# A change to a kernel

A Trainium2 kernel in Tile for eight cores. Each change is traced through the code before it is run; then its result is given, and at the end why.

## The inputs

From the reference program:

~~~python
D_MODEL = 1024
BATCH = 1
SEQ = 512
DEPTH = 1
MLA_HEADS = 8
MLA_Q_RANK = 384
MLA_KV_RANK = 256
MLA_NOPE = 64
MLA_ROPE = 32
MLA_V = 64
ROPE_BASE = 10000.0
DIFF_HEADS = 4
DIFF_D = 64
IN_SPLITS = (MLA_Q_RANK, MLA_KV_RANK, MLA_ROPE,
             2 * DIFF_HEADS * DIFF_D, 2 * DIFF_HEADS * DIFF_D, DIFF_HEADS * 2 * DIFF_D)
IN_WIDTH = sum(IN_SPLITS)
IN_OFFSETS = tuple(int(v) for v in np.cumsum(IN_SPLITS)[:-1])
REL_BUCKETS = 32
REL_MAX_DIST = 128
MEM_LEN = 256
MEM_HEADS = 4
MEM_HEAD_DIM = D_MODEL // MEM_HEADS
D_FF = 2816
Q_BLOCK = 128
ALPHA = (2.0 * DEPTH) ** 0.25
BETA = (8.0 * DEPTH) ** -0.25
LN_EPS = 1e-5
RMS_EPS = 1e-6
kernel_name = "hybrid_mla_diffattn_macaron_deepnorm"
~~~

The reference program's inputs, by name, type and shape, before any split over the cores:

~~~text
x: bfloat16 [1, 512, 1024]
mem: bfloat16 [1, 256, 1024]
rel_bias: bfloat16 [32, 8]
ffn1_w1: bfloat16 [1, 1024, 2816]
ffn1_w3: bfloat16 [1, 1024, 2816]
ffn1_w2: bfloat16 [1, 2816, 1024]
ln1_g: bfloat16 [1, 1024]
ln1_b: bfloat16 [1, 1024]
w_in: bfloat16 [1, 1024, 2208]
q_norm_g: bfloat16 [1, 384]
kv_norm_g: bfloat16 [1, 256]
w_q_b: bfloat16 [1, 384, 768]
w_kv_b: bfloat16 [1, 256, 1024]
lam_q1: bfloat16 [1, 64]
lam_k1: bfloat16 [1, 64]
lam_q2: bfloat16 [1, 64]
lam_k2: bfloat16 [1, 64]
diff_norm_g: bfloat16 [1, 128]
w_gate: bfloat16 [1, 1024, 2048]
b_gate: bfloat16 [1, 2048]
w_up_mla: bfloat16 [1, 512, 1024]
w_up_diff: bfloat16 [1, 512, 1024]
w_o: bfloat16 [1, 1024, 1024]
ln2_g: bfloat16 [1, 1024]
ln2_b: bfloat16 [1, 1024]
mem_w_q: bfloat16 [1, 1024, 1024]
mem_w_kv: bfloat16 [1, 1024, 2048]
mem_w_o: bfloat16 [1, 1024, 1024]
ln3_g: bfloat16 [1, 1024]
ln3_b: bfloat16 [1, 1024]
ffn2_w1: bfloat16 [1, 1024, 2816]
ffn2_w3: bfloat16 [1, 1024, 2816]
ffn2_w2: bfloat16 [1, 2816, 1024]
ln4_g: bfloat16 [1, 1024]
ln4_b: bfloat16 [1, 1024]
~~~

## The kernel

This version passes the check below. Parts that the changes do not touch are left out, as marked.

~~~python
import math
import numpy as np
import concourse.bass as bass
from concourse import mybir
BF = mybir.dt.bfloat16
F16 = mybir.dt.float16
F32 = mybir.dt.float32
ALU = mybir.AluOpType
ACTF = mybir.ActivationFunctionType
AX = mybir.AxisListType
GROUPS = [list(range(8))]
SHARD = ("core_a", "core_b", "hbm")
# ... lines 13 to 35 left out
    same = (p[:, None] % 64 == p[None, :] % 64).astype(np.float32)
# ... lines 37 to 57 left out
def kernel(tc, ins, outs):
    nc = tc.nc
    out = outs[0]
    pe, dve, act, pool_e, sp = nc.tensor, nc.vector, nc.scalar, nc.gpsimd, nc.sync
    squares, ropeq, ropek, onehot, par = _tables()
    c_sq = nc.inline_tensor(squares, name="c_squares")
    c_rq = nc.inline_tensor(ropeq, name="c_ropeq")
# ... lines 65 to 67 left out
    pid = sp.partition_id()
    def gate(dmas, after):
        for d in dmas:
            tc.add_manual_dep(d.ins, after.ins.name,
                              mybir.DependencyInfo(mybir.DependencyClass.Sync, mybir.DependencyReason.DATA), reason="prefetch window")
# ... lines 73 to 77 left out
    ):
        def st(name, shape, dt, tag=None):
            return sb.tile(shape, dt, name=name, tag=tag or name)
        def pt(name, shape, bank, dt=F32):
            return ps.tile(shape, dt, name=name, tag=f"bank{bank}")
        def kk(j):
            return j // 2 + 4 * (j % 2)
# ... lines 85 to 96 left out
        sp.dma_start(out=sqf[:, 0:128], in_=c_sq[:, 0:128])
# ... lines 98 to 103 left out
        sp.dma_start(out=w2a[:, 0:2, :], in_=v2[0:256, :].rearrange("(k p) d -> p k d", p=128))
        sp.dma_start(out=w2a[0:96, 2, :], in_=v2[256:352, :])
        ohb = st("ohb", [33, 640], BF, tag="th0")
        pool_e.dma_start(out=ohb[:], in_=c_oh[:, :])
        relb = st("relb", [33, 1], BF)
        pool_e.memset(relb[:], NEG)
        pool_e.dma_start(out=relb[0:32, :], in_=ins["rel_bias"][:, :])
        pool_e.dma_start(out=sqf[:, 128:384], in_=c_sq[:, 128:384])
        jmb = st("jmb", [128, 256], BF)
        pool_e.dma_start(out=jmb[:], in_=c_sq[:, 384:640])
        gvec = st("gvec", [54, 128], BF)
        row = 0
        grow = {}
        for nm in ("ln1_g", "ln1_b", "ln2_g", "ln2_b", "ln3_g", "ln3_b", "q_norm_g", "kv_norm_g", "diff_norm_g"):
            n = ins[nm].shape[1] // 128
            pool_e.dma_start(out=gvec[row:row + n, :], in_=ins[nm][0].rearrange("(k p) -> k p", p=128))
            grow[nm] = row
            row += n
        lamv = st("lamv", [128, 4, 64], BF)
        for i, nm in enumerate(("lam_q1", "lam_k1", "lam_q2", "lam_k2")):
            pool_e.dma_start(out=lamv[:, i, :], in_=ins[nm][0:1, :].broadcast_to([128, 64]))
        mems = st("mems", [128, 2, 1024], BF, tag="wA")
        sp.dma_start(out=mems[:], in_=ins["mem"][0].rearrange("(t p) d -> p t d", p=128))
        wmk = st("wmk", [128, 8, 128], BF, tag="r1")
        wmv = st("wmv", [128, 8, 128], BF, tag="r2")
        wmkv_v = ins["mem_w_kv"][0].rearrange("(k p) f -> p k f", p=128)
        sp.dma_start(out=wmk[:], in_=wmkv_v[:, :, bass.ds(pid * 128, 128)])
        sp.dma_start(out=wmv[:], in_=wmkv_v[:, :, bass.ds(pid * 128 + 1024, 128)])
# ... lines 132 to 135 left out
        def bias_table():
            for i in range(2):
                gps = pt(f"gps{i}", [1, 320], 6 + i)
                pe.matmul(gps[:], lhsT=relb[:], rhs=ohb[:, i * 320:(i + 1) * 320], start=True, stop=True)
                dve.tensor_copy(gsb[:, i * 320:(i + 1) * 320], gps[:])
            sp.dma_start(out=gdr[:], in_=gsb[:])
            base_loads()
        xown = st("xown", [128, 512], BF)
        x_rows = ins["x"][0, bass.ds(pid * 64, 64), :]
        winc = st("winc", [128, 8, 672], BF)
        win_v = ins["w_in"][0].rearrange("(k p) f -> p k f", p=128)
        wqk = st("wqk", [128, 8, 128], BF)
        wvd = st("wvd", [128, 8, 128], BF)
        wqb = st("wqb", [128, 3, 96], BF)
        wkvb = st("wkvb", [128, 2, 128], BF)
        rqt = st("rqt", [128, 512], F32)
        rkt = st("rkt", [128, 64], F32)
        part = st("part", [128, 2], F32)
        def base_loads():
            sp.dma_start(out=xown[0:64, :], in_=x_rows[:, 0:512])
            sp.dma_start(out=xown[64:128, :], in_=x_rows[:, 512:1024])
# ... lines 157 to 168 stand in the diff
        def bulk(out_ap, in_ap, after=None):
            d = sp.dma_start(out=out_ap, in_=in_ap)
            if len(paced) >= 3:
                gate([d], paced[-3])
            if after is not None:
                gate([d], after)
            paced.append(d)
        def bulk_sq(name, v, tag, after=None):
            w = st(name, [128, 8, 1024], BF, tag=tag)
            for k in range(8):
                bulk(w[:, k, :], v[:, k, :], after)
            return w
        idb = st("idb", [128, 128], BF)
        dve.tensor_copy(idb[:], sqf[:, 0:128])
        idh = st("idh", [128, 128], F16)
        dve.tensor_copy(idh[:], sqf[:, 0:128])
# ... lines 185 to 187 left out
        dve.tensor_scalar(out=alh[:, 0, :], in0=sqf[:, 0:128], scalar1=a_hi, scalar2=None, op0=ALU.mult)
        dve.tensor_scalar(out=alh[:, 1, :], in0=sqf[:, 0:128], scalar1=a_lo, scalar2=None, op0=ALU.mult)
        avg = sqf[:, 128:256]
        dif = sqf[:, 256:384]
        wps = pt("wps", [128, 512], 0)
# ... lines 193 to 195 left out
        pool_e.memset(bg[:], 0.0)
        pool_e.dma_start(out=bg[0:1, :], in_=ins["b_gate"][0:1, :])
        ones1 = st("ones1", [128, 64], BF)
        pool_e.memset(ones1[:], 0.0)
        pool_e.memset(ones1[0:1, :], 1.0)
        onesd = st("onesd", [128, 128], BF)
        pool_e.memset(onesd[:], 1.0 / 128)
        onesh = st("onesh", [128, 128], F16)
        pool_e.memset(onesh[:], 1.0)
# ... lines 205 to 209 left out
        def x_chunk(k):
            tp = pt(f"xtp{k}", [128, 4, 128], 6 + k % 2, BF)
# ... lines 212 to 222 left out
        def ffn(rhs, w13, w2, nm, cc, sems, rcv, before=None):
            hp = [[pt(f"{nm}h{m}{i}", [128, 512], 2 * m + i) for i in range(2)] for m in range(3)]
            for ks in (range(0, 4), range(4, 8)):
                order = [(k, m) for k in ks for m in range(3)] if ks[0] == 0 else [(k, m) for m in range(3) for k in ks]
                for k, m in order:
                    if before is not None:
                        before(k, m)
                    o, n = MS[m]
                    for i in range(2):
                        pe.matmul(hp[m][i][0:n, :], lhsT=w13[:, k if nm == "f1" else kk(k), i, o:o + n], rhs=rhs(k),
                                  start=k == 0, stop=k == 7)
            aT = st(nm + "aT", [128, 3, 512], BF, tag="aT")
            sl = st(nm + "sl", [128, 3, 512], BF, tag="sl")
            for m in range(3):
                n = MS[m][1]
                act.activation(sl[0:n, m, :], hp[m][0][0:n, :], ACTF.Silu)
                dve.tensor_tensor(out=aT[0:n, m, :], in0=hp[m][1][0:n, :], in1=sl[0:n, m, :], op=ALU.mult)
            outs_ = []
            for q, (c0, w) in enumerate(PIECES):
                snd = st(f"{nm}snd{q}", [128, 8, w], BF, tag=f"snd{q}")
                per = 512 // w
                for g in range(0, 8 // per, 2):
                    ops = [pt(f"{nm}o{q}{g + e}", [128, per, w], (6, 7)[e] if q == 2 else (2, 3)[e] if q == 1 else (6, 7, 0, 1)[g + e]) for e in range(2)]
                    for ms in ((0, 1), (2,)):
                        for e, op in enumerate(ops):
                            for s in range(per):
                                t0 = (per * (g + e) + s) * 64
                                for m in ms:
                                    n = MS[m][1]
                                    for h in range(2):
                                        pe.matmul(op[h * 64:(h + 1) * 64, s, :], lhsT=aT[0:n, m, t0:t0 + 64],
                                                  rhs=w2[0:n, m, h * 512 + c0:h * 512 + c0 + w],
                                                  start=m == 0 and s == 0, stop=m == 2, skip_group_check=True)
                    for e, op in enumerate(ops):
                        dst = snd[:, per * (g + e):per * (g + e + 1), :]
                        if e == 0:
                            act.activation(dst, op[:], ACTF.Copy, scale=0.5)
                        else:
                            dve.tensor_scalar(out=dst, in0=op[:], scalar1=0.5, scalar2=None, op0=ALU.mult)
# ... lines 262 to 268 stand in the diff
                wps = pt(f"wps{warm_count[0]}", [128, 512], 0)
# ... lines 270 to 299 stand in the diff
            tps = [pt(nm + f"tp{i}", [128, 2, 128], 6 + i, F16) for i in range(2)]
            hT = st(nm + "hT", [128, 8, 64], F16)
            for b in range(4):
                pe.transpose(tps[b // 2][:, b % 2, :], xh[:, b * 128:(b + 1) * 128], idh[:])
            for b in range(4):
                for h in range(2):
                    k = b + 4 * h
                    j = 2 * b + h
                    src = tps[b // 2][:, b % 2, h * 64:(h + 1) * 64]
                    g = gT[:, gi + k:gi + k + 1]
                    bb = gT[:, bi + k:bi + k + 1]
                    if b < 2:
                        dve.tensor_scalar(out=hT[:, j, :], in0=src, scalar1=g, scalar2=bb, op0=ALU.mult, op1=ALU.add)
                    else:
                        act.activation(hT[:, j, :], src, ACTF.Identity, bias=bb, scale=g)
            return hT
        def residual(yt, hT):
            for q in range(2):
                for b in (2 * q, 2 * q + 1):
                    for a in range(2):
                        for h in range(2):
                            pe.matmul(yt[q][h * 64:(h + 1) * 64, (b % 2) * 128:(b % 2) * 128 + 128],
                                      lhsT=hT[:, 2 * b + h, :], rhs=alh[:, a, :],
                                      start=b % 2 == 0 and a == 0, stop=False, skip_group_check=True)
        def reduce8(yt, rcv):
            for q, (c0, w) in enumerate(PIECES):
                for r in range(8):
                    pe.matmul(yt[c0 // 256][:, c0 % 256:c0 % 256 + w], lhsT=idb[:], rhs=rcv[q][:, r, :], start=False, stop=r == 7, skip_group_check=True)
# ... lines 328 to 331 left out
        def side():
            gtp = pt("gtp", [128, 54], 7, BF)
            pe.transpose(gtp[:], gvec[:], idb[0:54, 0:54])
            dve.tensor_copy(gT[:], gtp[:])
            dve.tensor_scalar(out=dgs[:], in0=gT[:, grow["diff_norm_g"]:grow["diff_norm_g"] + 1], scalar1=0.8, scalar2=None, op0=ALU.mult)
            dve.tensor_tensor(out=lt[:, 0, :], in0=lamv[:, 0, :], in1=lamv[:, 1, :], op=ALU.mult)
            dve.tensor_tensor(out=lt[:, 1, :], in0=lamv[:, 2, :], in1=lamv[:, 3, :], op=ALU.mult)
            dve.tensor_reduce(out=ls[:], in_=lt[:], op=ALU.add, axis=AX.X)
        def x_ahead(k, m):
            if (k, m) == (3, 2):
                bias_table()
            if (k, m) == (4, 2):
                side()
            if m != 0:
                return
            for c in ((0, 1) if k == 0 else (k + 1, k + 2) if k in (1, 3, 5) else ()):
# ... lines 348 to 362 stand in the diff
            mkb = jmb[:, 128:256]
            y1 = [pt(f"y1{q}", [128, 256], 4 + q)[:] for q in range(2)]
            for q in range(2):
                for a in range(2):
                    pe.matmul(y1[q], lhsT=alh[:, a, :], rhs=xown[:, q * 256:(q + 1) * 256], start=a == 0, stop=False, skip_group_check=True)
            mT = st("mT", [128, 8, 256], BF, tag="wg0")
            for t in range(2):
                tp = pt(f"mtp{t}", [128, 8, 128], 0 + t, BF)
                for k in range(8):
                    pe.transpose(tp[:, k, :], mems[:, t, k * 128:(k + 1) * 128], idb[:])
                if t == 0:
                    dve.tensor_copy(mT[:, :, t * 128:(t + 1) * 128], tp[:])
# ... lines 375 to 397 stand in the diff
            cpb = pt("cpb", [128, 384], 3)
            for j in range(8):
                pe.matmul(cpa[0:64, 0:384], lhsT=h1T[:, j, :], rhs=winc[:, kk(j), 0:384], start=j == 0, stop=j == 7)
                pe.matmul(cpb[64:128, 0:288], lhsT=h1T[:, j, :], rhs=winc[:, kk(j), 384:672], start=j == 0, stop=j == 7)
            scr = st("scr", [128, 384], BF)
            ss = st("ss", [128, 1], F32)
            act.activation(scr[0:64, :], cpa[0:64, :], ACTF.Square, scale=384 ** -0.5, accum_out=ss[0:64, :])
            cn = st("cn", [128, 384], F16)
            dve.memset(cn[64:128, 256:320], 0.0)
            kr1 = st("kr1", [128, 32], F32)
            kr2 = st("kr2", [128, 32], F32)
            dve.tensor_tensor(out=kr1[64:128, :], in0=cpb[64:128, 256:288], in1=rkt[64:128, 0:32], op=ALU.mult)
            dve.tensor_tensor(out=kr2[64:128, 0:16], in0=cpb[64:128, 272:288], in1=rkt[64:128, 32:48], op=ALU.mult)
            dve.tensor_tensor(out=kr2[64:128, 16:32], in0=cpb[64:128, 256:272], in1=rkt[64:128, 48:64], op=ALU.mult)
# ... lines 412 to 436 stand in the diff
            cT = st("cT", [128, 384], F16)
            dve.tensor_copy(cT[:], ctp[:].rearrange("p a b -> p (a b)"))
            inc = cc.remote_dma_broadcast_einops(cA[:].rearrange("p r j t -> p r (j t)"), cT[:],
                                                 remote_sem=cc.sems[5], repeat="R p f -> S p R f")
            c_sent = cc.last_trigger
            cc.wait_inc(cc.sems[5], inc, acquire=[cA[:]])
            inc = cc.remote_dma_broadcast_einops(kvA[:], mkv[:], remote_sem=cc.sems[6], repeat="R p f -> S p R f")
            cc.wait_inc(cc.sems[6], inc, acquire=[kvA[:]])
        wq = st("wq", [128, 3, 128], F16)
        wk = st("wk", [128, 2, 128], F16)
        for b in range(3):
            g = gT[:, grow["q_norm_g"] + b:grow["q_norm_g"] + b + 1]
            pool_e.tensor_scalar(out=wq[:, b, 0:96], in0=wqb[:, b, :], scalar1=g, scalar2=None, op0=ALU.mult)
            pool_e.tensor_scalar(out=wq[:, b, 96:112], in0=wqb[:, b, 80:96], scalar1=g, scalar2=None, op0=ALU.mult)
            pool_e.tensor_scalar(out=wq[:, b, 112:128], in0=wqb[:, b, 64:80], scalar1=g, scalar2=None, op0=ALU.mult)
        for b in range(2):
            g = gT[:, grow["kv_norm_g"] + b:grow["kv_norm_g"] + b + 1]
            pool_e.tensor_scalar(out=wk[:, b, :], in0=wkvb[:, b, :], scalar1=g, scalar2=None, op0=ALU.mult)
        wu = st("wu", [128, 8, 1024], BF, tag="wA")
        for i, nm in enumerate(("w_up_mla", "w_up_diff")):
            v = ins[nm][0].rearrange("(k p) f -> p k f", p=128)
            for k in range(4):
                bulk(wu[:, 4 * i + k, :], v[:, k, :], c_sent)
        sq_v = {nm: ins[nm][0].rearrange("(k p) f -> p k f", p=128) for nm in ("w_o", "mem_w_q", "mem_w_o")}
        wo = bulk_sq("wo", sq_v["w_o"], "wB")
        wmq = bulk_sq("wmq", sq_v["mem_w_q"], "wg1")
        w13b, w2b, vs, v2 = ffn_tiles("ffn2")
        def load_ffn2():
            for i in range(2):
                for k0 in range(0, 8, 2):
                    bulk(w13b[:, k0:k0 + 2, i, :], vs[i][:, k0:k0 + 2, :])
            bulk(w2b[:, 0:2, :], v2[0:256, :].rearrange("(k p) d -> p k d", p=128))
            bulk(w2b[0:96, 2, :], v2[256:352, :])
        g4 = st("g4", [128, 2, 512], BF)
# ... lines 471 to 484 stand in the diff
                n = self.n
                self.m = st(self.nm + "nm", [128, 1], F32, tag=f"nm{self.idx % 2}")
                dve.tensor_reduce(out=self.m[:], in_=self.s[:, 0:n], op=ALU.max, axis=AX.X, negate=True)
            def soft(self):
                n = self.n
# ... lines 490 to 503 stand in the diff
                    act.copy(self.pT[:, 0:self.n], self.tp[:, 0:self.n])
                else:
                    dve.tensor_copy(self.pT[:, 0:self.n], self.tp[:, 0:self.n])
            def out(self):
                i = self.i
                op = pt(self.nm + "o", [128, 128], self.obank)
                for b in range(i + 1):
# ... lines 511 to 517 stand in the diff
            pe.matmul(qps[0:64, :], lhsT=wqk[:, kk(j), 0:64], rhs=hAj(j), start=j == 0, stop=j == 7)
            pe.matmul(kps[64:128, :], lhsT=wqk[:, kk(j), 64:128], rhs=hAj(j), start=j == 0, stop=j == 7)
        act.activation(dq[0:64, :], qps[0:64, :], ACTF.Copy, scale=0.125)
        dve.tensor_copy(dk[0:64, :], kps[64:128, :])
        vps = pt("vps", [128, 4, 128], 1)
        def values(ts):
# ... lines 524 to 530 stand in the diff
        rD = st("rD", [128, 8, 64], F16)
        oM = st("oM", [128, 8, 64], F16)
        rM = st("rM", [128, 8, 64], F16)
        mq = st("mq", [128, 512], F16)
        mk = st("mk", [128, 512], F16)
        vM = st("vM", [128, 4, 128], F16)
        def diff_bias(sp_, i, n):
            pe.matmul(sp_[:, 0:n], lhsT=jb, rhs=hank[:, 512 - n:512], start=False, stop=True, skip_group_check=True)
        def causal(sp_, i, n):
            pe.matmul(sp_[:, i * 128:n], lhsT=idb[:], rhs=mkb, start=False, stop=True, skip_group_check=True)
        def mla_qk():
            pool_e.tensor_copy(mk[64:128, :].rearrange("p (r t) -> p r t", r=8), cA[64:128, :, 5, :])
            qp = pt("qp", [128, 512], 2)
            for b in range(3):
                pe.matmul(qp[:], lhsT=wq[:, b, :], rhs=cA[:, :, 2 * b, :], start=b == 0, stop=b == 2)
            kp = pt("kp", [128, 512], 3)
            for b in range(2):
                pe.matmul(kp[:], lhsT=wk[:, b, :], rhs=cA[:, :, 2 * b + 1, :], start=b == 0, stop=b == 1)
            return qp, kp
        def mla_v():
            vmp = pt("vmp", [128, 4, 64], 1)
            for t in range(4):
                for b in range(2):
                    for h in range(2):
                        pe.matmul(vmp[h * 64:(h + 1) * 64, t, :], lhsT=cA[:, 2 * t + h, 2 * b + 1, :], rhs=wk[:, b, 64:128], start=b == 0, stop=b == 1)
            return vmp
# ... lines 557 to 566 stand in the diff
            U[1].scores()
# ... lines 568 to 596 stand in the diff
                    U[t - 1].out()
                    if t - 1 in (3, 7):
                        r, o, i = (rD, oD, 0) if t - 1 == 3 else (rM, oM, 1)
                        inc = cc.remote_dma_broadcast_einops(r[:], o[:], remote_sem=cc.sems[i], rearrange="R p S f -> S p R f")
                        cc.wait_inc(cc.sems[i], inc, acquire=[r[:]])
# ... lines 602 to 608 stand in the diff
            residual(y2, h1T)
# ... lines 610 to 618 stand in the diff
            for a in range(2):
                dve.tensor_scalar(out=odg[:, a, :], in0=idh[:], scalar1=ors[:, a:a + 1], scalar2=None, op0=ALU.mult)
                pe.matmul(orb[:, a * 128:(a + 1) * 128], lhsT=onesh[:], rhs=odg[:, a, :], start=True, stop=True)
            odn = st("odn", [128, 4, 64], F16)
            dve.scalar_tensor_tensor(out=odn[:].rearrange("p a b -> p (a b)"), in0=od[:].rearrange("p a b -> p (a b)"), scalar=dgs[:],
                                     in1=orb[:], op0=ALU.mult, op1=ALU.mult)
            omp = st("omp", [128, 4, 64], F16)
            dve.tensor_tensor(out=omp[:], in0=rM[:, 0::2, :], in1=rM[:, 1::2, :], op=ALU.add)
            zs = []
            for i, src in ((1, odn), (0, omp)):
                yp = pt(f"up{i}", [128, 512], 6 + i)
                for b in range(4):
# ... lines 631 to 645 stand in the diff
            for b in range(4):
                for i, z in enumerate(zs):
                    pe.matmul(ztp[b // 2][:, (b % 2) * 128:(b % 2) * 128 + 128], lhsT=z[:, b * 128:(b + 1) * 128], rhs=idh[:],
                              start=i == 0 and b % 2 == 0, stop=i == 1, skip_group_check=True)
            dve.tensor_scalar(out=zf[:, 0:256], in0=ztp[0][:], scalar1=0.5, scalar2=None, op0=ALU.mult)
            act.activation(zf[:, 256:512], ztp[1][:], ACTF.Copy, scale=0.5)
# ... lines 652 to 666 stand in the diff
            ml = st("ml", [128, 2], F32)
            mrl = st("mrl", [128, 2], F32)
            mpT = st("mpT", [128, 2, 2, 128], F16)
            moT = st("moT", [128, 8, 64], F16)
            dg = [st(f"mdg{a}", [128, 128], F16) for a in range(2)]
            for a in range(2):
                msp = pt(f"msp{a}", [128, 256], (1, 0)[a])
                for c in range(2):
                    for h in range(2):
                        m = 2 * (2 * a + h) + c
                        pe.matmul(msp[h * 64:(h + 1) * 64, :], lhsT=mqT[:, m, :], rhs=kvA[:, m, 0:256], start=c == 0, stop=c == 1)
                dve.tensor_reduce(out=mnm[:, a:a + 1], in_=msp[:], op=ALU.max, axis=AX.X, negate=True)
                act.activation(mp[:, a, :], msp[:], ACTF.Exp, bias=mnm[:, a:a + 1], scale=1.0, accum_out=ml[:, a:a + 1])
            residual(y3, h2T)
            for a in range(2):
                dve.reciprocal(out=mrl[:, a:a + 1], in_=ml[:, a:a + 1])
                dve.tensor_scalar(out=dg[a][:], in0=idh[:], scalar1=mrl[:, a:a + 1], scalar2=None, op0=ALU.mult)
                mtp = pt(f"mtp_{a}", [128, 2, 128], 2 + a)
# ... lines 685 to 693 stand in the diff
                    hd = m // 2
                    for c in range(2):
                        pe.matmul(mop[:, m % 4, :], lhsT=kvA[:, m, 256 + c * 128:256 + (c + 1) * 128],
                                  rhs=mpT[:, a, c, (hd % 2) * 64:(hd % 2) * 64 + 64], start=c == 0, stop=c == 1)
                if a == 0:
                    dve.tensor_copy(moT[:, 0:4, :], mop[:])
                else:
                    act.copy(moT[:, 4:8, :], mop[:])
            project(y3, moT, wmo, lambda j: j)
            wsil = st("wsil", [128, 1], F32)
            act.activation(wsil[:], half[:], ACTF.Silu)
# ... lines 705 to 711 stand in the diff
            xo2 = st("xo2", [128, 512], BF, tag="th1")
            xo3 = st("xo3", [128, 512], BF)
            reduce8(y4, rcv2)
            mean, rstd, nmr = norm(y4, "l4")
            dve.tensor_scalar(out=xo[:, 0:256], in0=y4[0], scalar1=mean, scalar2=rstd[:], op0=ALU.subtract, op1=ALU.mult)
            act.activation(xo[:, 256:512], y4[1], ACTF.Identity, bias=nmr[:], scale=rstd[:])
            for q in range(2):
                s = slice(q * 256, q * 256 + 256)
                dve.tensor_tensor(out=xo2[:, s], in0=xo[:, s], in1=g4[:, 0, s], op=ALU.mult)
                dve.tensor_tensor(out=xo3[:, s], in0=xo2[:, s], in1=g4[:, 1, s], op=ALU.add)
                inc = cc.remote_dma_broadcast_einops(oA[:, q], xo3[:, s], remote_sem=cc.sems[7 + q], repeat="R p f -> S p R f")
                cc.wait_inc(cc.sems[7 + q], inc, acquire=[oA[:, q]])
        ov = out[0].rearrange("(r t) (h q c) -> h q t r c", r=8, h=2, q=2)
        for q in range(2):
            sp.dma_start(out=ov[0, q], in_=oA[0:64, q])
            act.dma_start(out=ov[1, q], in_=oA[64:128, q])
~~~

## The check

Each version is built for the chip and then run in the instruction-level simulator with its race detector on. The run must end, and the outputs must be finite and agree with the reference within bounds. A version can fail by a data race, a semaphore race, a deadlock, NaN or inf, wrong values, a read of memory that it has not written, or a refusal by the build. The simulator fills memory that was never written with NaN and refuses most reads of bytes that still belong to an earlier tile. Tile gives a tile its slot at its first write; tiles of one tag take their slots in the order in which the code first writes them, while other ready work may be reordered; a deadlock over slots is found when the kernel is built. The race detector takes semaphore waits and drains, with what follows from them, as order. Queue order serves between TensorE's matmuls and transposes, except in the row-tile case below; on another engine it does not order a compute instruction's write after an earlier compute instruction's read, whatever the distance. It also counts as data races, when nothing orders them, two engines on one PSUM bank and 32-partition quadrant, reads included; two matmuls from different row tiles of one tiling mode into one bank and quadrant; and two Pool instructions in which different Q7 cores both read or both write the same 16 partitions, the cores being counted from each operand's start partition. A wait on an engine's compute instruction covers its earlier compute instructions. Most reads of SBUF or PSUM bytes last written under another tensor's name are refused, padding included.

## Change 1, to the kernel above

~~~diff
--- before.py
+++ after.py
@@ -157,12 +157,6 @@
             for k0 in range(0, 8, 2):
                 sp.dma_start(out=winc[:, k0:k0 + 2, :], in_=win_v[:, k0:k0 + 2, 0:672])
             sp.dma_start(out=hank[:], in_=bass.AP(tensor=g0.tensor, offset=g0.offset, ap=[[1, 128], [1, 512]]))
-            sp.dma_start(out=wqk[:, :, 0:64], in_=win_v[:, :, bass.ds(pid * 64 + 672, 64)])
-            sp.dma_start(out=wqk[:, :, 64:128], in_=win_v[:, :, bass.ds(pid * 64 + 1184, 64)])
-            sp.dma_start(out=wvd[:], in_=win_v[:, :, bass.ds((pid // 2) * 128 + 1696, 128)])
-            sp.dma_start(out=wqb[:], in_=ins["w_q_b"][0].rearrange("(k p) f -> p k f", p=128))
-            sp.dma_start(out=wkvb[:], in_=ins["w_kv_b"][0].rearrange("(k p) f -> p k f", p=128))
-            sp.dma_start(out=rqt[64:128, :], in_=c_rq[:, :])
             sp.dma_start(out=rkt[64:128, :], in_=c_rk[bass.ds(pid * 64, 64), :])
             sp.dma_start(out=part[:], in_=c_par[bass.ds(pid, 1), :, :].rearrange("o p t -> (o p) t"))
         paced = []
@@ -262,7 +256,10 @@
                 inc = cc.remote_dma_broadcast_einops(rcv[q][:], snd[:], remote_sem=sems[q], rearrange="R p S f -> S p R f")
                 cc.wait_inc(sems[q], inc, acquire=[rcv[q][:]])
         half = st("halfc", [128, 1], F32)
-        dve.memset(half[:], -0.5)
+        pool_e.memset(half[:], -0.5)
+        epsv = st("epsv", [128, 3], F32)
+        pool_e.memset(epsv[:], 0.0)
+        pool_e.memset(epsv[:, 1:2], 1e-5)
         warm_count = [0]
         def keep_warm(n):
             if n:
@@ -270,30 +267,28 @@
                 warm_count[0] += 1
                 for _ in range(n):
                     pe.matmul(wps[:], lhsT=idb[:], rhs=warm[:], start=True, stop=True)
-        def norm(ys, nm, warm_n=0):
+        def norm(ys, nm, fill=(lambda: None, lambda: None)):
             bs = st(nm + "bs", [128, 2, 6], F32, tag="bs")
             for q in range(2):
                 dve.bn_stats(out=bs[:, q, :], in_=ys[q])
-            keep_warm(warm_n // 2)
+            fill[0]()
             mv = st(nm + "mv", [128, 2], F32, tag="mv")
             dve.bn_aggr(out=mv[:], in_=bs[:].rearrange("p a b -> p (a b)"))
             sp_ = pt(nm + "sps", [128, 4], 6)
             pe.matmul(sp_[:, 0:2], lhsT=avg, rhs=mv[:], start=True, stop=True)
             pe.matmul(sp_[:, 2:3], lhsT=dif, rhs=mv[:, 0:1], start=True, stop=True)
-            keep_warm(warm_n)
+            fill[1]()
             s3 = st(nm + "s3", [128, 4], F32, tag="s3")
-            dve.tensor_copy(s3[:, 0:3], sp_[:, 0:3])
+            dve.tensor_tensor(out=s3[:, 0:3], in0=sp_[:, 0:3], in1=epsv[:], op=ALU.add)
             var = st(nm + "var", [128, 1], F32, tag="var")
             dve.scalar_tensor_tensor(out=var[:], in0=s3[:, 2:3], scalar=s3[:, 2:3], in1=s3[:, 1:2], op0=ALU.mult, op1=ALU.add)
-            ve = st(nm + "ve", [128, 1], F32, tag="ve")
-            pool_e.tensor_scalar(out=ve[:], in0=var[:], scalar1=1e-5, scalar2=None, op0=ALU.add)
             rstd = st(nm + "rstd", [128, 1], F32, tag="rstd")
-            pool_e.tensor_tensor(out=rstd[:], in0=ve[:], in1=half[:], op=ALU.pow)
+            pool_e.tensor_tensor(out=rstd[:], in0=var[:], in1=half[:], op=ALU.pow)
             nmr = st(nm + "nmr", [128, 1], F32, tag="nmr")
             dve.scalar_tensor_tensor(out=nmr[:], in0=s3[:, 0:1], scalar=-1.0, in1=rstd[:], op0=ALU.mult, op1=ALU.mult)
             return s3[:, 0:1], rstd, nmr
-        def ln_T(ys, nm, gi, bi):
-            mean, rstd, nmr = norm(ys, nm, 6)
+        def ln_T(ys, nm, gi, bi, fill=None):
+            mean, rstd, nmr = norm(ys, nm, fill or (lambda: keep_warm(2), lambda: keep_warm(5)))
             xh = st(nm + "xh", [128, 512], F16, tag="xh")
             dve.tensor_scalar(out=xh[:, 0:256], in0=ys[0], scalar1=mean, scalar2=rstd[:], op0=ALU.subtract, op1=ALU.mult)
             act.activation(xh[:, 256:512], ys[1], ACTF.Identity, bias=nmr[:], scale=rstd[:])
@@ -348,15 +343,17 @@
                 x_chunk(c)
         rcv1 = receivers("f1")
         kvA = st("kvA", [128, 8, 512], F16, tag="big_a")
-        hA = st("hA", [128, 2, 8, 4, 64], F16, tag="wB")
+        hAt = st("hA", [128, 2, 8, 4, 64], F16, tag="wB")
+        hA = [hAt[:, i] for i in range(2)]
         cA = st("cA", [128, 8, 6, 64], F16)
         def send_h(cc, dst, hT, sems):
-            for i in range(2):
-                inc = cc.remote_dma_broadcast_einops(dst[:, i].rearrange("p r j t -> p r (j t)"),
-                                                     hT[:, 4 * i:4 * i + 4, :].rearrange("p j t -> p (j t)"),
+            for i, d in enumerate(dst):
+                j0, n = (0, dst[0].shape[2]) if i == 0 else (dst[0].shape[2], d.shape[2])
+                inc = cc.remote_dma_broadcast_einops(d.rearrange("p r j t -> p r (j t)"),
+                                                     hT[:, j0:j0 + n, :].rearrange("p j t -> p (j t)"),
                                                      remote_sem=sems[i], repeat="R p f -> S p R f")
-                cc.wait_inc(sems[i], inc, acquire=[dst[:, i]])
-        with tc.collective(replica_groups=GROUPS, shared_outs=[r[:] for r in rcv1] + [hA[:], cA[:], kvA[:]], sems=7) as cc:
+                cc.wait_inc(sems[i], inc, acquire=[d])
+        with tc.collective(replica_groups=GROUPS, shared_outs=[r[:] for r in rcv1] + [hAt[:], cA[:], kvA[:]], sems=7) as cc:
             ffn(lambda k: xT[:, k, :], w13a, w2a, "f1", cc, cc.sems[0:3], rcv1, before=x_ahead)
             p_sent = cc.last_trigger
             jb = jmb[:, 0:128]
@@ -375,23 +372,31 @@
                 else:
                     act.copy(mT[:, :, t * 128:(t + 1) * 128], tp[:])
             mkv = st("mkv", [128, 512], F16)
-            mvp = pt("mvp", [128, 2, 128], 3)
-            for t in range(2):
-                for k in range(8):
-                    pe.matmul(mvp[:, t, :], lhsT=mT[:, k, t * 128:(t + 1) * 128], rhs=wmv[:, k, :], start=k == 0, stop=k == 7)
-            dve.tensor_copy(mkv[:, 256:512], mvp[:].rearrange("p a b -> p (a b)"))
-            mkp = pt("mkp", [128, 256], 2)
-            for k in range(8):
-                pe.matmul(mkp[:], lhsT=wmk[:, k, :], rhs=mT[:, k, :], start=k == 0, stop=k == 7)
-            act.copy(mkv[:, 0:256], mkp[:])
             le = st("le", [128, 2], F32)
             act.activation(le[:], ls[:], ACTF.Exp)
+            wg_v = ins["w_gate"][0].rearrange("(k p) f -> p k f", p=128)
+            gate([sp.dma_start(out=wqk[:, :, 0:64], in_=win_v[:, :, bass.ds(pid * 64 + 672, 64)])], p_sent)
+            gate([sp.dma_start(out=wqk[:, :, 64:128], in_=win_v[:, :, bass.ds(pid * 64 + 1184, 64)])], p_sent)
+            gate([sp.dma_start(out=wvd[:], in_=win_v[:, :, bass.ds((pid // 2) * 128 + 1696, 128)])], p_sent)
+            gate([sp.dma_start(out=wqb[:], in_=ins["w_q_b"][0].rearrange("(k p) f -> p k f", p=128))], p_sent)
+            gate([sp.dma_start(out=wkvb[:], in_=ins["w_kv_b"][0].rearrange("(k p) f -> p k f", p=128))], p_sent)
+            gate([sp.dma_start(out=rqt[64:128, :], in_=c_rq[:, :])], p_sent)
+            wg = [None, bulk_sq("wg1", wg_v[:, :, 1024:2048], "wg1", p_sent)]
+            reduce8(y1, rcv1)
+            def mem_values():
+                mvp = pt("mvp", [128, 2, 128], 3)
+                for t in range(2):
+                    for k in range(8):
+                        pe.matmul(mvp[:, t, :], lhsT=mT[:, k, t * 128:(t + 1) * 128], rhs=wmv[:, k, :], start=k == 0, stop=k == 7)
+                act.copy(mkv[:, 256:512], mvp[:].rearrange("p a b -> p (a b)"))
+            def mem_keys():
+                mkp = pt("mkp", [128, 256], 2)
+                for k in range(8):
+                    pe.matmul(mkp[:], lhsT=wmk[:, k, :], rhs=mT[:, k, :], start=k == 0, stop=k == 7)
+                act.copy(mkv[:, 0:256], mkp[:])
+            h1T = ln_T(y1, "l1", grow["ln1_g"], grow["ln1_b"], (mem_values, mem_keys))
             nlam = st("nlam", [128, 1], F32)
             dve.scalar_tensor_tensor(out=nlam[:], in0=le[:, 1:2], scalar=-0.2, in1=le[:, 0:1], op0=ALU.add, op1=ALU.subtract)
-            wg_v = ins["w_gate"][0].rearrange("(k p) f -> p k f", p=128)
-            wg = [None, bulk_sq("wg1", wg_v[:, :, 1024:2048], "wg1", p_sent)]
-            reduce8(y1, rcv1)
-            h1T = ln_T(y1, "l1", grow["ln1_g"], grow["ln1_b"])
             send_h(cc, hA, h1T, cc.sems[3:5])
             wg[0] = bulk_sq("wg0", wg_v[:, :, 0:1024], "wg0", cc.last_trigger)
             cpa = pt("cpa", [128, 384], 2)
@@ -412,25 +417,26 @@
             act.activation(scr[64:128, 0:256], cpb[64:128, 0:256], ACTF.Square, scale=256 ** -0.5, accum_out=ss[64:128, :])
             for i in range(2):
                 dve.tensor_tensor(out=cn[64:128, 320 + 32 * i:352 + 32 * i], in0=kr1[64:128, :], in1=kr2[64:128, :], op=ALU.add)
+            rc = st("rc", [128, 1], F32)
             se = st("se", [128, 1], F32)
-            pool_e.tensor_scalar(out=se[:], in0=ss[:], scalar1=1e-6, scalar2=None, op0=ALU.add)
-            rc = st("rc", [128, 1], F32)
+            dve.tensor_scalar(out=se[:], in0=ss[:], scalar1=1e-6, scalar2=None, op0=ALU.add)
             pool_e.tensor_tensor(out=rc[:], in0=se[:], in1=half[:], op=ALU.pow)
             dve.tensor_scalar(out=cn[0:64, 0:384], in0=cpa[0:64, 0:384], scalar1=rc[0:64, :], scalar2=None, op0=ALU.mult)
             act.activation(cn[64:128, 0:256], cpb[64:128, 0:256], ACTF.Copy, scale=rc[64:128, :])
             th = [None, None]
-            def gate_unit(i):
-                gp = pt(f"gate{i}", [128, 512], (1, 0)[i])
-                for j in range(8):
+            def gate_part(i, gp, j0, j1):
+                for j in range(j0, min(j1, 8)):
                     for h in range(2):
                         pe.matmul(gp[h * 64:(h + 1) * 64, :], lhsT=h1T[:, j, :], rhs=wg[i][:, kk(j), h * 512:(h + 1) * 512], start=j == 0, stop=False)
+                if j1 <= 8:
+                    return
                 for h in range(2):
                     c0 = i * 1024 + h * 512
                     pe.matmul(gp[h * 64:(h + 1) * 64, :], lhsT=ones1[:], rhs=bg[:, c0:c0 + 512], start=False, stop=True)
                 t = st(f"th{i}", [128, 512], F32)
                 act.activation(t[:], gp[:], ACTF.Tanh, scale=0.5)
                 th[i] = t
-            gate_unit(1)
+            gate_part(1, pt("gate1", [128, 512], 1), 0, 9)
             ctp = pt("ctp", [128, 3, 128], 1, F16)
             for b in range(3):
                 pe.transpose(ctp[:, b, :], cn[:, b * 128:(b + 1) * 128], idh[:])
@@ -471,14 +477,14 @@
         for i, nm in enumerate(("ln4_g", "ln4_b")):
             for h in range(2):
                 sp.dma_start(out=g4[h * 64:(h + 1) * 64, i, :], in_=ins[nm][0:1, h * 512:(h + 1) * 512].broadcast_to([64, 512]))
-        S_BANKS = (4, 5, 0)
+        S_BANKS = (4, 5)
         class Unit:
             def __init__(self, n_, nm, i, qT, kT, vv, extra, dst, obank):
                 self.idx, self.nm, self.i, self.qT, self.kT, self.vv, self.extra, self.dst, self.obank = n_, nm + str(i), i, qT, kT, vv, extra, dst, obank
                 self.n = (i + 1) * 128
             def scores(self):
                 i, n = self.i, self.n
-                self.s = pt(self.nm + "s", [128, 512], S_BANKS[self.idx % 3])
+                self.s = pt(self.nm + "s", [128, 512], S_BANKS[self.idx % 2])
                 pe.matmul(self.s[:, 0:n], lhsT=self.qT[:, i * 128:(i + 1) * 128], rhs=self.kT[:, 0:n], start=True, stop=False, skip_group_check=True)
                 self.extra(self.s, i, n)
             def peak(self):
@@ -490,14 +496,15 @@
                 self.p = st(self.nm + "p", [128, 512], F16, tag=f"p{self.idx % 2}")
                 self.l = st(self.nm + "l", [128, 1], F32, tag=f"l{self.idx % 2}")
                 act.activation(self.p[:, 0:n], self.s[:, 0:n], ACTF.Exp, bias=self.m[:], scale=1.0, accum_out=self.l[:])
-            def scale(self):
+            def rescale(self):
                 rl = st(self.nm + "rl", [128, 1], F32, tag=f"rl{self.idx % 2}")
                 dve.reciprocal(out=rl[:], in_=self.l[:])
-                dg = st(self.nm + "dg", [128, 128], F16, tag=f"dg{self.idx % 2}")
-                dve.tensor_scalar(out=dg[:], in0=idh[:], scalar1=rl[:], scalar2=None, op0=ALU.mult)
+                self.dg = st(self.nm + "dg", [128, 128], F16, tag=f"dg{self.idx % 2}")
+                dve.tensor_scalar(out=self.dg[:], in0=idh[:], scalar1=rl[:], scalar2=None, op0=ALU.mult)
+            def turn(self):
                 self.tp = pt(self.nm + "tp", [128, 512], 6 + self.idx % 2)
                 for b in range(self.i + 1):
-                    pe.matmul(self.tp[:, b * 128:(b + 1) * 128], lhsT=self.p[:, b * 128:(b + 1) * 128], rhs=dg[:], start=True, stop=True)
+                    pe.matmul(self.tp[:, b * 128:(b + 1) * 128], lhsT=self.p[:, b * 128:(b + 1) * 128], rhs=self.dg[:], start=True, stop=True)
             def flip(self):
                 self.pT = st(self.nm + "pT", [128, 512], F16, tag=f"pT{self.idx % 2}")
                 if self.i == 2:
@@ -511,7 +518,7 @@
                     pe.matmul(op[:], lhsT=self.vv[:, b, :], rhs=self.pT[:, b * 128:(b + 1) * 128], start=b == 0, stop=b == i)
                 act.copy(self.dst[:, 2 * i:2 * i + 2, :].rearrange("p s t -> p (s t)"), op[:])
         def hAj(j):
-            return hA[:, j // 4, :, j % 4, :]
+            return hA[j // 4][:, :, j % 4, :]
         qps = pt("qps", [128, 512], 2)
         kps = pt("kps", [128, 512], 3)
         for j in range(8):
@@ -524,7 +531,7 @@
             for t in ts:
                 for j in range(8):
                     for h in range(2):
-                        pe.matmul(vps[h * 64:(h + 1) * 64, t, :], lhsT=hA[:, j // 4, 2 * t + h, j % 4, :], rhs=wvd[:, kk(j), :], start=j == 0, stop=j == 7)
+                        pe.matmul(vps[h * 64:(h + 1) * 64, t, :], lhsT=hA[j // 4][:, 2 * t + h, j % 4, :], rhs=wvd[:, kk(j), :], start=j == 0, stop=j == 7)
         values((0, 1))
         vD = st("vD", [128, 4, 128], F16)
         oD = st("oD", [128, 8, 64], F16)
@@ -557,10 +564,10 @@
         units = [Unit(e, "d", i, dq, dk, vD, diff_bias, oD, 2) for e, i in enumerate((3, 2, 1, 0))]
         units += [Unit(4 + e, "m", i, mq, mk, vM, causal, oM, 3 - 2 * (e % 2)) for e, i in enumerate((3, 2, 1, 0))]
         od = st("od", [128, 4, 64], F32)
-        hB = st("hB", [128, 2, 8, 4, 64], F16, tag="winc")
+        hB = [st("hB0", [128, 8, 2, 64], F16, tag="r1")[:], st("hB1", [128, 8, 6, 64], F16, tag="winc")[:]]
         rcv2 = receivers("f2")
         oA = st("oA", [128, 2, 8, 256], BF, tag="big_b")
-        with tc.collective(replica_groups=GROUPS, shared_outs=[rD[:], rM[:], hB[:], oA[:]] + [r[:] for r in rcv2], sems=9) as cc:
+        with tc.collective(replica_groups=GROUPS, shared_outs=[rD[:], rM[:], hB[0], hB[1], oA[:]] + [r[:] for r in rcv2], sems=9) as cc:
             U = units
             N = len(U)
             U[0].scores()
@@ -568,29 +575,33 @@
             U[0].peak()
             U[0].soft()
             values((2, 3))
-            qp, kp = mla_qk()
+            gp0 = pt("gate0", [128, 512], 0)
             for t in range(N + 1):
+                if t < N:
+                    U[t].rescale()
+                if t + 2 < N:
+                    U[t + 2].scores()
+                if t < N:
+                    U[t].turn()
+                if t == 0:
+                    qp, kp = mla_qk()
                 if t + 1 < N:
                     U[t + 1].peak()
                     U[t + 1].soft()
                 if t == 0:
                     act.copy(vD[:], vps[:])
-                if t < N:
-                    U[t].scale()
-                if t == 0:
                     act.copy(mk[0:64, :], kp[0:64, :])
-                    act.activation(mq[0:64, :], qp[0:64, :], ACTF.Copy, scale=96 ** -0.5)
-                if t + 2 < N:
-                    U[t + 2].scores()
-                if t == 0:
-                    vmp = mla_v()
                 if t < N:
                     U[t].flip()
                 if t == 0:
+                    vmp = mla_v()
+                if t == 1:
                     dve.tensor_tensor(out=mq[64:128, :], in0=qp[64:128, :], in1=rqt[64:128, :], op=ALU.mult)
-                if t == 1:
+                    act.activation(mq[0:64, :], qp[0:64, :], ACTF.Copy, scale=96 ** -0.5)
                     for i in range(2):
                         act.activation(vM[:, :, i * 64:i * 64 + 64], vmp[:], ACTF.Copy, scale=part[:, i:i + 1])
+                if t >= 4:
+                    gate_part(0, gp0, (t - 4) * 2, (t - 4) * 2 + 2)
                 if t == N:
                     dve.scalar_tensor_tensor(out=od[:], in0=rD[:, 1::2, :], scalar=nlam[:], in1=rD[:, 0::2, :], op0=ALU.mult, op1=ALU.add)
                 if t >= 1:
@@ -602,7 +613,6 @@
             m_sent = cc.last_trigger
             osq = st("osq", [128, 256], BF)
             act.activation(osq[:], od[:].rearrange("p a b -> p (a b)"), ACTF.Square)
-            gate_unit(0)
             wmo = bulk_sq("wmo", sq_v["mem_w_o"], "wg0")
             load_ffn2()
             y2 = [pt(f"y2{q}", [128, 256], 4 + q)[:] for q in range(2)]
@@ -610,9 +620,9 @@
             oss = pt("oss", [128, 2], 2)
             for a in range(2):
                 pe.matmul(oss[:, a:a + 1], lhsT=osq[:, a * 128:(a + 1) * 128], rhs=onesd[:, 0:1], start=True, stop=True)
+            ors = st("ors", [128, 2], F32)
             ove = st("ove", [128, 2], F32)
             dve.tensor_scalar(out=ove[:], in0=oss[:], scalar1=1e-6, scalar2=None, op0=ALU.add)
-            ors = st("ors", [128, 2], F32)
             pool_e.tensor_tensor(out=ors[:], in0=ove[:], in1=half[:].broadcast_to([128, 2]), op=ALU.pow)
             odg = st("odg", [128, 2, 128], F16)
             orb = pt("orb", [128, 256], 3)
@@ -631,15 +641,16 @@
                     for h in range(2):
                         pe.matmul(yp[h * 64:(h + 1) * 64, :], lhsT=src[:, b, :], rhs=wu[:, 4 * i + b, h * 512:(h + 1) * 512], start=b == 0, stop=b == 3)
                 z = st(f"z{i}", [128, 512], F16)
-                dve.scalar_tensor_tensor(out=z[:], in0=th[i][:], scalar=1.0, in1=yp[:], op0=ALU.add, op1=ALU.mult)
+                for q in range(2):
+                    c = slice(q * 256, q * 256 + 256)
+                    dve.scalar_tensor_tensor(out=z[:, c], in0=th[i][:, c], scalar=1.0, in1=yp[:, c], op0=ALU.add, op1=ALU.mult)
                 zs.append(z)
             def project(yt, zT, w, kmap):
-                for j in range(8):
-                    for q in range(2):
-                        for h in range(2):
-                            pe.matmul(yt[q][h * 64:(h + 1) * 64, :], lhsT=zT[:, j, :],
-                                      rhs=w[:, kmap(j), h * 512 + q * 256:h * 512 + q * 256 + 256],
-                                      start=False, stop=j == 7, skip_group_check=True)
+                for j, q in [(j, q) for j in range(4) for q in range(2)] + [(j, q) for q in range(2) for j in range(4, 8)]:
+                    for h in range(2):
+                        pe.matmul(yt[q][h * 64:(h + 1) * 64, :], lhsT=zT[:, j, :],
+                                  rhs=w[:, kmap(j), h * 512 + q * 256:h * 512 + q * 256 + 256],
+                                  start=False, stop=j == 7, skip_group_check=True)
             zT = st("zT", [128, 8, 64], F16)
             zf = zT[:].rearrange("p a b -> p (a b)")
             ztp = [pt(f"ztp{g}", [128, 256], 2 + g) for g in range(2)]
@@ -652,15 +663,15 @@
             project(y2, zT, wo, kk)
             h2T = ln_T(y2, "l2", grow["ln2_g"], grow["ln2_b"])
             mqT = st("mqT", [128, 8, 64], F16)
-            for g in range(2):
-                mqp = pt(f"mqp{g}", [128, 4, 64], 2 + g)
-                for m in range(4 * g, 4 * g + 4):
-                    for j in range(8):
-                        pe.matmul(mqp[:, m % 4, :], lhsT=wmq[:, kk(j), m * 128:(m + 1) * 128], rhs=h2T[:, j, :], start=j == 0, stop=j == 7)
-                if g == 0:
-                    dve.tensor_scalar(out=mqT[:, 0:4, :], in0=mqp[:], scalar1=1.0 / 16, scalar2=None, op0=ALU.mult)
-                else:
-                    act.activation(mqT[:, 4:8, :], mqp[:], ACTF.Copy, scale=1.0 / 16)
+            mqp = [pt(f"mqp{g}", [128, 4, 64], 2 + g) for g in range(2)]
+            for js in (range(0, 4), range(4, 8)):
+                for g in range(2):
+                    for m in range(4 * g, 4 * g + 4):
+                        for j in js:
+                            pe.matmul(mqp[g][:, m % 4, :], lhsT=wmq[:, kk(j), m * 128:(m + 1) * 128], rhs=h2T[:, j, :],
+                                      start=j == 0 and m % 4 == 0, stop=j == 7, skip_group_check=True)
+            dve.tensor_scalar(out=mqT[:, 0:4, :], in0=mqp[0][:], scalar1=1.0 / 16, scalar2=None, op0=ALU.mult)
+            act.activation(mqT[:, 4:8, :], mqp[1][:], ACTF.Copy, scale=1.0 / 16)
             y3 = [pt(f"y3{q}", [128, 256], 4 + q)[:] for q in range(2)]
             mnm = st("mnm", [128, 2], F32)
             mp = st("mp", [128, 2, 256], F16)
@@ -685,9 +696,9 @@
                 for c in range(2):
                     pe.matmul(mtp[:, c, :], lhsT=mp[:, a, c * 128:(c + 1) * 128], rhs=dg[a][:], start=True, stop=True)
                 if a == 0:
+                    act.copy(mpT[:, a, :, :], mtp[:])
+                else:
                     dve.tensor_copy(mpT[:, a, :, :], mtp[:])
-                else:
-                    act.copy(mpT[:, a, :, :], mtp[:])
             for a in range(2):
                 mop = pt(f"mop{a}", [128, 4, 64], 6 + a)
                 for m in range(4 * a, 4 * a + 4):
@@ -705,7 +716,7 @@
             h3T = ln_T(y3, "l3", grow["ln3_g"], grow["ln3_b"])
             send_h(cc, hB, h3T, cc.sems[2:4])
             keep_warm(7)
-            ffn(lambda j: hB[:, j // 4, :, j % 4, :], w13b, w2b, "f2", cc, cc.sems[4:7], rcv2)
+            ffn(lambda j: hB[0][:, :, j, :] if j < 2 else hB[1][:, :, j - 2, :], w13b, w2b, "f2", cc, cc.sems[4:7], rcv2)
             y4 = [pt(f"y4{q}", [128, 256], 4 + q)[:] for q in range(2)]
             residual(y4, h3T)
             xo = st("xo", [128, 512], F16)
~~~

### Trace

1. The hunks in order.
 - `base_loads`: loses the DMAs of `wqk`, `wvd`, `wqb`, `wkvb`, `rqt`.
 - `half`: set on Pool. New `epsv` [128,3] F32.
 - `norm`: `fill` pair; the eps comes from `epsv`; `ve` is gone.
 - `hAt`/`hA` list; `send_h` takes a list of APs.
 - First collective: memory K/V becomes fills (banks 3, 2); the removed DMAs return, gated on `p_sent`; `nlam` moves.
 - `se` goes to DVE; `gate_unit` becomes `gate_part`.
 - `S_BANKS` has two banks; `scale` splits into `rescale` and `turn`.
 - `hB` becomes two tiles, tags `r1` and `winc`.
 - Unit loop reordered; `gate0` spread over it in bank 0.
 - `ove`/`ors` swap; `z` in halves; `project` and `mqp` loops reordered; `mpT` copies swap engines; f2 `rhs` indices change.

2. Moved loads. Are all readers after the writes, under the same names? `wqb` and `wkvb` are read by Pool when building `wq`, `wk`; `wqk` in the `qps`/`kps` loop; `wvd` in `values`; `rqt` at t=1. All are later in the code than the new DMAs, so Tile gives each a wait. The gate is on `p_sent = cc.last_trigger`, the last f1 send. Could that send need one of these loads, closing a cycle? f1 needs `w13a`, `w2a`, `xT`, and the bias table `hank`; none moved. Later SP DMAs stand behind the gate, but `wg1` was already gated on `p_sent`. No cycle.

3. `norm`. `epsv` is zeroed, then column 1 set to 1e-5, both by Pool over the same partitions, so each Q7 core rewrites its own. All three columns are written before the read. `s3` = (mean, variance + 1e-5, dif); `var = dif*dif + s3[:,1]`, so eps is added once and the mean column gets 0. The `tensor_tensor` has one PSUM input (`sp_`) and one SBUF input, legal on VectorE. Pool's pow reads `var` and `half` in SBUF, both F32 [128,1]. `norm(y4, "l4")` uses the default no-op pair.

4. Fills in l1. `mem_values` runs after `reduce8(y1, rcv1)`. `mvp` is in bank 3, `mkp` in bank 2; y1 in 4 and 5, `l1sps` in 6. The earlier tiles of banks 2 and 3 are f1's, evacuated to `snd`; the next are `cpa` (2) and `cpb` (3), after the `mkv` copies in code. In `mvp`, the t=1 group's start clears bits only, and t=0 is already complete, so its data stays. `mT` (tag `wg0`) is read here, and `wg[0]` is first written after `send_h`. Do the fills need anything that comes from the LN? `mT`, `wmv` and `wmk` do not depend on it. `mkv` is complete before its broadcast. `nlam` is read first at t==N.

5. `send_h`. For `hA`, `dst[0].shape[2]` is 4: slices 0:4 and 4:8, as before. For `hB`, shape[2] is 2 for `hB0`: j 0:2, then j0=2, n=6, 2:8. Destinations flatten to [128,8,128] and [128,8,384]; sources to 128 and 384. The readers: `hA[j//4][:, :, j%4, :]`; f2 takes `hB[0]` for j<2 and `j-2` of `hB[1]`, so j=7 reads index 5 of 6. Semaphores `sems[2:4]` still have one send each.

6. `hB` storage. `hB0` is 8*2*64*2 = 2048 bytes, exactly `wmk`'s 8*128*2. `hB1` is 6144 bytes in `winc`'s 10752. `wmk` was last read in `mem_keys` and `winc` in `cpa`/`cpb`, both in the first collective. Does a receiver also use tag `r1`? `receivers` is left out. If `rcv2[1]` did share it, its first write would be the q=1 send of f2, after all first-layer matmuls have read `hB0` on this core; whether the collective accepts two shared outputs with one slot is not shown. This stays an unresolved risk, no printed fault.

7. `gate_part`. The call `(1, ..., 0, 9)` runs j 0..7, then bias and tanh. For i=0: t=4 takes j 0,1; t=5 2,3; t=6 4,5; t=7 6,7 with j1=8, returning; t=8 has an empty range and j1=10, so bias and tanh. Each j occurs once, start at j=0 per 64-partition half; the halves are different quadrants, so neither start clears the other's bits. Bank 0 now belongs to `gate0` alone: scores left it, and `wps` comes next only in l2 after the tanh. `wmo` in `wg0` follows the loop's last read of `wg[0]`.

8. Loop with two score banks. Before: U[0] in 4, U[1] in 5, U[0].soft done. t=0: U[2].scores needs bank 4, whose readers peak and soft of U[0] precede it. At t, U[t+2] takes U[t]'s bank, and U[t].soft was traced at t-1. t=3: U[5] takes 5 after U[3].soft of t=2. `turn` uses bank 6+t%2, freed by flip at t-2. `dg`, `rl`, `l`, `p`, `pT` alternate; U[t].flip follows U[t-2].out of iteration t-1. Could `rescale` read an unwritten `l`? U[t].soft is earlier, at t-1.

9. MLA tiles. `qp` (2) and `kp` (3) are written at t=0 after `qps`/`kps` were copied. `mk[0:64]` is copied at t=0; `mq` at t=1. Does U[4].scores come first? It is at t=2, after both. U[0].out wants bank 2 at t=1, after the two `qp` reads printed above it. `vmp` (1) follows the `vD` copy of `vps`; `vM` is made at t=1 and first used by U[4].out at t=5 (bank 3, free of `kp`). U[5].out in bank 1 follows `vmp`'s reads. No slot cycle.

10. `mqp`. Only m%4==0, j==0 starts in each bank. M=128 covers all four quadrants, so that start clears the whole bank's bits; by the Trainium skill's PSUM page, m=1..3 at j=0 then find clear bits and overwrite, and later j add. Interleaving j halves issues no second start. TensorE writes land in issue order, by the same page. Is the second half reading an incomplete `h2T`? Tile tracks each slice. Closed.

11. The rest. `project` still visits each (j, q) once: j 0..3 for both q, then 4..7 for q=0 and for q=1; stop at j=7, start False over `residual`. The `z` halves cover 512. `se` covers both halves of `ss`, each written by a Square with its `accum_out`. The `mpT` swap keeps one bank per engine (2 for ACT, 3 for DVE). `ors` before `ove` only moves declarations.

12. Weighing. No printed line yields a race, an unwritten read or wrong arithmetic. The riskiest new access is `hB0` in `r1`, whose printed earlier user is closed by `mem_keys`' last read of `wmk`; the hidden receiver tags leave some chance of a slot deadlock. Next is the two-bank score rotation, closed by `U[t + 1].soft()` one trip before its bank is reused. The forecast is that the version passes.

Verdict before the run: it passes the check (chance of passing: 73 in 100).

### Result

The version passed the check.

## Why change 1 passed

A near version deadlocked:

~~~text
concourse.bass_interp.DeadlockException: Deadlock detected!
Tile hB0_839 (needed by I-845, InstRemoteDMABroadcastHostgenTriggerAnt from kernel.py::564) is waiting for a slot of tag 'cA' of pool 'sb' (bufs=1); all of that tag's slots are held by cA_212.
Tile wmo_1114 (needed by I-1115, InstDMACopy from kernel.py::164) is waiting for a slot of tag 'wg0' of pool 'sb' (bufs=1); all of that tag's slots are held by wg0_655.
If the tiles on a line above must be live at the same time, raise bufs= for their tag or give some of them another tag.
[cut]
~~~

From that version to this one (the hunks that bear on the fault; 5 others are left out):

~~~diff
--- before.py
+++ after.py
@@ -559,8 +565,8 @@
         units += [Unit(4 + e, "m", i, mq, mk, vM, causal, oM, 3 - 2 * (e % 2)) for e, i in enumerate((3, 2, 1, 0))]
         od = st("od", [128, 4, 64], F32)
-        hB = [st("hB0", [128, 8, 2, 64], F16, tag="cA"), st("hB1", [128, 8, 6, 64], F16, tag="winc")]
+        hB = [st("hB0", [128, 8, 2, 64], F16, tag="r1")[:], st("hB1", [128, 8, 6, 64], F16, tag="winc")[:]]
         rcv2 = receivers("f2")
         oA = st("oA", [128, 2, 8, 256], BF, tag="big_b")
-        with tc.collective(replica_groups=GROUPS, shared_outs=[rD[:], rM[:], hB[0][:], hB[1][:], oA[:]] + [r[:] for r in rcv2], sems=9) as cc:
+        with tc.collective(replica_groups=GROUPS, shared_outs=[rD[:], rM[:], hB[0], hB[1], oA[:]] + [r[:] for r in rcv2], sems=9) as cc:
             U = units
             N = len(U)
~~~

The fragile place is where `hB` lives. `hB0` is a shared output of the second collective, and in the near version it took `tag="cA"`. The message says `hB0_839` was needed by I-845, a remote broadcast trigger traced to the near version's `with tc.collective(...)` line, not to the late `send_h(cc, hB, h3T, ...)`. So a shared output needs its slot when the collective opens. This rule comes from the message.

With one buffer per tag, the slot was held by `cA_212`. The last readers of `cA` are in `mla_qk` and `mla_v`, inside that same collective. The opening waited for the readers, and the readers, likely through queue order or the scheduler's ordering after the opening, for the opening. The `wmo`/`wg0` line of the message is likely a consequence: `wg[0]` is read by `gate_part(0, ...)` in the same stalled loop.

In the passing version, `hB` is `st("hB0", ..., tag="r1")` and `st("hB1", ..., tag="winc")`. Of the printed holders, `wmk` in `r1` is last read in `mem_keys`, and `winc` in the `cpa`/`cpb` matmuls. Both lie in the first collective, so both slots are free before the opening.

On a chip. No chip run of this version is shown, and a pass in the simulator leaves that open.

The trace in hindsight. The forecast was right. Step 6 decided it: it named `hB0` in `r1` and closed the printed holders with reads in the first collective. Two steps are false in part. Step 2 counts `hank` among what f1 needs; the printed code only loads it during f1 and reads it in `diff_bias`, so the finding of no cycle stands. Step 6 says of a receiver, "its first write would be the q=1 send of f2"; by the near message shared outputs need their slots when the collective opens, so any sharing would bite there. Its sizes recount correctly: 2048 bytes for `hB0` and `wmk`, 6144 for `hB1`, 10752 for `winc`. The pass settles its doubt about the tags of `receivers`, which rested on left-out lines: no slot deadlock arises. Steps 7, 8 and 9 recount correctly for the eight units, the nine trips of the loop and the two score banks.

To carry over. When a collective's shared output moves to another tile's tag, check that the old tile's last reader comes before that collective opens, or at least does not itself wait for the opening; that it comes before the send that fills the buffer is not enough.
